# A change to a kernel

A Trainium2 kernel in Tile. Each change is traced through the code before it is run; then its result is given, and at the end why.

## The inputs

From the reference program:

~~~python
D_MODEL = 1024
BATCH = 1
SEQ = 256
DEPTH = 2
PLE_DIM = 256
N_EVEN = (DEPTH + 1) // 2
N_ODD = DEPTH // 2
DA_HEADS = 4
DA_HEAD_DIM = 64
DA_V_DIM = 2 * DA_HEAD_DIM
DA_QK_WIDTH = DA_HEADS * 2 * DA_HEAD_DIM
DA_WIDTH = DA_HEADS * DA_V_DIM
ROPE_THETA = 500000.0
ROT_DIM = DA_HEAD_DIM // 4
Q_BLOCK = 128
SC_WIDTH = 512
SC_WIDTH_CONV = 3
EVEN_IN_WIDTH = 3 * DA_QK_WIDTH // 2 * 2 // 2 * 0 + DA_QK_WIDTH * 2 + DA_WIDTH + 3 * SC_WIDTH
GM_WIDTH = D_MODEL
GM_GROUPS = 8
GM_GROUP_CH = GM_WIDTH // GM_GROUPS
GM_CHUNK = 128
D_FF = 2816
N_EXPERTS = 8
TOP_K = 2
MOE_BLOCK = 256
RMS_EPS = 1e-6
LN_EPS = 1e-5
kernel_name = "hybrid_diffattn_shortconv_gmlp_moe_ple"
_drawn_inputs = setup_inputs
def setup_inputs(seed: int = 0) -> dict:
    key = jax.random.key(seed)
    ks = list(jax.random.split(key, 40))
    cnt = [0]
    def nk():
        cnt[0] += 1
        return ks[cnt[0] - 1]
    def nrm(shape, scale):
        return scale * jax.random.normal(nk(), shape, jnp.float32)
    def gain(shape):
        return 1.0 + nrm(shape, 0.05)
    x = nrm((BATCH, SEQ, D_MODEL), 1.0)
    p = nrm((DEPTH, BATCH, SEQ, PLE_DIM), 1.0)
    positions = (jax.random.randint(nk(), (BATCH, 1), 0, 1024, jnp.int32)
                 + jnp.arange(SEQ, dtype=jnp.int32)[None, :])
    dsc = D_MODEL ** -0.5
    return {
        "x": x,
        "p": p,
        "positions": positions,
        "ln_mix": gain((DEPTH, D_MODEL)),
        "ln_ffn": gain((DEPTH, D_MODEL)),
        "ln_ple": gain((DEPTH, D_MODEL)),
        "a_w_in": nrm((N_EVEN, D_MODEL, EVEN_IN_WIDTH), dsc),
        "a_lambda": nrm((N_EVEN, 4, DA_HEAD_DIM), 0.1),
        "a_subln": gain((N_EVEN, DA_V_DIM)),
        "a_conv_w": nrm((N_EVEN, SC_WIDTH, SC_WIDTH_CONV), SC_WIDTH_CONV ** -0.5),
        "a_w_out": nrm((N_EVEN, DA_WIDTH + SC_WIDTH, D_MODEL), (DA_WIDTH + SC_WIDTH) ** -0.5),
        "ffn_w1": nrm((N_EVEN, D_MODEL, D_FF), dsc),
        "ffn_w3": nrm((N_EVEN, D_MODEL, D_FF), dsc),
        "ffn_w2": nrm((N_EVEN, D_FF, D_MODEL), D_FF ** -0.5),
        "c_w_in": nrm((N_ODD, D_MODEL, 2 * GM_WIDTH), dsc),
        "c_ln_g": gain((N_ODD, GM_WIDTH)),
        "c_ln_b": nrm((N_ODD, GM_WIDTH), 0.02),
        "c_w_s": nrm((N_ODD, GM_GROUPS, GM_CHUNK, GM_CHUNK), GM_CHUNK ** -0.5),
        "c_b_s": 1.0 + nrm((N_ODD, GM_GROUPS, GM_CHUNK), 0.1),
        "c_w_out": nrm((N_ODD, GM_WIDTH, D_MODEL), GM_WIDTH ** -0.5),
        "router_w": nrm((N_ODD, D_MODEL, N_EXPERTS), dsc),
        "moe_w1": nrm((N_ODD, N_EXPERTS, D_MODEL, D_FF), dsc),
        "moe_w3": nrm((N_ODD, N_EXPERTS, D_MODEL, D_FF), dsc),
        "moe_w2": nrm((N_ODD, N_EXPERTS, D_FF, D_MODEL), D_FF ** -0.5),
        "ple_gate": nrm((DEPTH, D_MODEL, D_MODEL), dsc),
        "ple_proj": nrm((DEPTH, PLE_DIM, D_MODEL), PLE_DIM ** -0.5),
        "final_norm": gain((D_MODEL,)),
    }
def setup_inputs(seed=0):
    import zlib
    import numpy as np
    out = dict(_drawn_inputs(seed))
    spreads = {}
    factors = {'ln_ple': 3.459, 'c_ln_b': 4.948, 'c_ln_g': 3.056}
    for name, (base, spread) in spreads.items():
        noise = np.random.default_rng([zlib.crc32(name.encode()), seed]).standard_normal(out[name].shape)
        drawn = base * np.exp(spread * noise) if base else spread * noise
        out[name] = jnp.asarray(drawn.astype(out[name].dtype))
    for name, factor in factors.items():
        out[name] = (out[name] * factor).astype(out[name].dtype)
    return out
~~~

## The kernel

This version passes the check below. Parts that the changes do not touch are left out, as marked.

~~~python
import math
from contextlib import ExitStack
import numpy as np
import concourse.bass as bass
import concourse.tile as tile
from concourse import mybir
from concourse._compat import with_exitstack
F32 = mybir.dt.float32
F32R = mybir.dt.float32r
BF = mybir.dt.bfloat16
I32 = mybir.dt.int32
U32 = mybir.dt.uint32
ET = mybir.EngineType
# ... lines 14 to 17 left out
P = 128
D = 1024
F = 2816
NE = 8
# ... lines 22 to 24 left out
SLICES = [384] * 6 + [256] * 2
SOFF = [sum(SLICES[:i]) for i in range(len(SLICES))]
NSL = len(SLICES)
RAWC = 3072
CVC = 1536
RAWA, RAWB = 4, 3
CVA, CVB = 4, 1
MAIN = [[(0, 512), (512, 512)], [(1024, 512), (1536, 512)], [(2048, 384), (2432, 384)]]
# ... lines 33 to 36 left out
    return sum(w for _, w in parts)
class Stream:
    def __init__(self, nc, raws, cvs, cols=RAWC, fixed=None):
        self.nc, self.raws, self.cvs, self.cols, self.fixed = nc, raws, cvs, cols, fixed
        self.specs, self.loaded, self.n_load = [], [], 0
        self.chunks, self.ready, self.n_conv = [], [], 0
        self.cur, self.pos, self.n_use = None, 0, 0
        self.spare = {}
        self.base, self.ahead, self.parts, self.stop = 0, len(cvs), 1, None
    def add(self, parts, lens):
        i = len(self.specs)
        self.specs.append(parts)
        off = 0
        for n in lens:
            self.chunks.append((i, off, n))
            off += n
    def rows(self, units, cut=0):
# ... lines 54 to 56 left out
        while i < len(units):
# ... lines 58 to 62 left out
            parts, off, a = [], 0, i
# ... lines 64 to 80 left out
    def piece(w, k, m, c0, n):
        return lambda: (w() if callable(w) else w)[k * P:(k + m) * P, c0:c0 + n].rearrange("(k p) f -> p k f", p=P)
# ... lines 83 to 87 left out
    def prefetch(self, most=99):
        depth = len(self.fixed[0]) if self.fixed else sum(n for _, n in self.raws)
        while self.n_load < len(self.specs):
            if self.n_load in self.spare:
                self.loaded.append((self.n_load, self.spare[self.n_load]))
                self.n_load += 1
                continue
            if sum(i not in self.spare for i, _ in self.loaded) >= min(depth, most):
                return
            if self.fixed:
                t = self.fixed[0][self.n_load % depth]
            else:
                q = (self.n_load - self.base - sum(self.base <= i < self.n_load for i in self.spare)) % depth
                pool = self.raws[0][0] if q < self.raws[0][1] else self.raws[1][0]
                t = pool.tile([P, RAWC], F32, tag="raw", name="raw")
            for off, w, m, src in self.specs[self.n_load]:
                self.nc.sync.dma_start(t[:, off:off + w * m].rearrange("p (k f) -> p k f", k=m), src())
            self.loaded.append((self.n_load, [(0, t)]))
            self.n_load += 1
# ... lines 107 to 112 left out
    def convert(self):
        while self.n_conv < min(self.stop or len(self.chunks), self.n_use + self.ahead):
            ti, off, n = self.chunks[self.n_conv]
            idx, raw = self.loaded[0]
            assert idx == ti
            base, raw = [u for u in raw if u[0] <= off][-1]
# ... lines 119 to 122 left out
                hi = cp.tile([P, CVC], F32R, tag="whi", name="whi")
                lo = cp.tile([P, CVC], F32R, tag="wlo", name="wlo")
# ... lines 125 to 134 left out
    def take(self, n):
        if self.cur is None or self.pos == self.cur[2]:
            self.convert()
            self.cur, self.pos = self.ready.pop(0), 0
            self.n_use += 1
        hi, lo, m = self.cur
        o = self.pos
        self.pos += n
        assert self.pos <= m
        return hi[:, o:o + n], lo[:, o:o + n]
@with_exitstack
def decoder_trunk(ctx: ExitStack, tc: tile.TileContext, x, p, positions, ln_mix, ln_ffn, ln_ple, a_w_in,
# ... lines 147 to 150 left out
    V, S, T, G = nc.vector, nc.scalar, nc.tensor, nc.gpsimd
    cst = ctx.enter_context(tc.tile_pool(name="cst", bufs=1))
    smp = ctx.enter_context(tc.tile_pool(name="smp", bufs=4))
    ohp = ctx.enter_context(tc.tile_pool(name="ohp", bufs=2))
    sop = ctx.enter_context(tc.tile_pool(name="sop", bufs=1))
    psp = ctx.enter_context(tc.tile_pool(name="psp", bufs=4, space=PSUM))
    rawp = ctx.enter_context(tc.tile_pool(name="rawp", bufs=RAWA))
    cvp = ctx.enter_context(tc.tile_pool(name="cvp", bufs=CVA))
    t4p = ctx.enter_context(tc.tile_pool(name="t4p", bufs=12))
# ... lines 160 to 163 left out
    fixed = {}
    def t4(shape=(P, 1024), dt=F32, name="t4"):
        if name in fixed:
            return fixed[name]
        return t4p.tile(list(shape), dt, tag="t4", name=name)
# ... lines 169 to 172 left out
    def bank(name="bank", g="B"):
        return psp.tile([P, 512], F32, tag="bank" + g, name=name)
# ... lines 175 to 180 left out
    def gain(src, i, eng=nc.gpsimd):
        t = t4(name="gain")
        eng.dma_start(t, bcast(src, D, i * D))
        return t
    g_row = t4(name="grow")
    nc.sync.dma_start(g_row[0:1], ln_mix[0:1])
    for sl in (slice(0, 512), slice(512, 1024)):
        nc.sync.dma_start(h[:, 0, sl], xs[:, 0, sl])
    st = Stream(nc, [(rawp, RAWA)], [cvp] * CVA + [cvp2] * CVB)
# ... lines 190 to 192 left out
    st.rows([(wi, k, CQK, 1024) for k in range(1, 8)] + [(wi, k, c, 512) for c in (CV, CC, CH, CB) for k in range(8)])
    wo = a_w_out[0]
    st.rows([(wo, k, 0, 1024) for k in (4, 5, 6, 7, 0, 1, 2, 3)])
    pp0, pg0, ci, co = ple_proj[0], ple_gate[0], c_w_in[0], c_w_out[0]
    pp1, pg1 = ple_proj[1], ple_gate[1]
    st.rows([(pp0, k, 0, 1024) for k in range(2)])
# ... lines 199 to 202 left out
    st.rows([(w2f, k, 0, 1024) for k in range(22)])
    st.rows([(pg0, k, 0, 1024) for k in range(8)])
    for c in (1024, 0):
        st.rows([(ci, k, c, 1024) for k in range(8)])
    st.rows([(co, k, 0, 1024) for k in range(8)])
    steps = [(e, s) for e in range(NE) for s in MAIN]
# ... lines 209 to 217 left out
    def down_rows(e, s, n=D):
        f0, nb = first_of(MAIN[s]) // P, wide(MAIN[s]) // P
        return [(m2[e], f0 + j, c, n) for c in range(0, D, n) for j in range(nb)]
    def add_steps():
        st.rows(up_rows(0, 0))
        for e in range(NE):
            st.rows(up_rows(e, 1) + down_rows(e, 0), 0 if e else 3)
            if not e:
                beside.append(len(st.specs) - 1)
# ... lines 227 to 233 left out
    def add_again(stream, e):
        def one(w, k, c, n):
            stream.add([(0, n, 1, stream.piece(w[0, e], k, 1, c, n))], [n])
        for up, down in zip(AGAIN + [[]], [[]] + AGAIN):
# ... lines 238 to 241 left out
            for c0, n in down:
# ... lines 243 to 247 left out
    st.parts = 2
    st.rows([(pp1, k, 0, 1024) for k in range(2)])
    st.rows([(pg1, k, 0, 1024) for k in range(8)])
    st.prefetch(1)
    nc.sync.dma_start(h[:, 1], xs[:, 1])
    st.prefetch(2)
# ... lines 254 to 263 left out
    st.prefetch()
    jp = t4((P, P), name="jp")
    G.iota(jp, pattern=[[1, P]], base=0, channel_multiplier=-1, allow_small_or_imprecise_dtypes=True)
    iota = cst.tile([P, P], F32, name="iota")
    G.iota(iota, pattern=[[1, P]], base=0, channel_multiplier=0, allow_small_or_imprecise_dtypes=True)
    iotah = cst.tile([P, 2, HALF], F32, name="iotah")
    G.iota(iotah, pattern=[[0, 2], [1, HALF]], base=0, channel_multiplier=0, allow_small_or_imprecise_dtypes=True)
    ident = cst.tile([P, P], F32, name="ident")
    V.tensor_scalar(ident, jp, 0.0, None, op0=ALU.is_equal)
    before = cst.tile([P, P], BF, name="before")
    V.tensor_scalar(before, jp, 0.0, None, op0=ALU.is_gt)
    identb = cst.tile([P, P], BF, name="identb")
    V.tensor_scalar(identb, jp, 0.0, None, op0=ALU.is_equal)
    maskb = cst.tile([P, P], BF, name="maskb")
    V.tensor_scalar(maskb, jp, 0.0, -1e30, op0=ALU.is_gt, op1=ALU.mult)
    onesf = t4((1, P), name="onesf")
# ... lines 280 to 285 left out
    euler = cst.tile([P, 1], F32, name="euler")
    V.memset(euler, math.e)
    def rstd_of(ms, eps, m=1, more=()):
        v = sm(m, name="var")
        G.tensor_scalar(v, ms, eps, None, op0=ALU.add)
        for part in more:
            G.tensor_add(v, v, part)
        r = smp.tile([P, m], F32, tag=f"r{m}", name="rstd")
        G.tensor_tensor(r, v, mhalf[:, :m], op=ALU.pow)
        return r
# ... lines 296 to 302 stand in the diff
            self.l = [f((P, 4, 256), F32R, name + "l") for f in al]
        def hi(self, k, tb=None):
            a = self.h[k // 4][:, k % 4]
            return a if tb is None else a[:, tb * P:(tb + 1) * P]
        def lo(self, k, tb=None):
            a = self.l[k // 4][:, k % 4]
            return a if tb is None else a[:, tb * P:(tb + 1) * P]
    hot = [False]
    def urgent(f):
        def run(*a, **k):
            if not hot[0]:
                return f(*a, **k)
            with tc.high_priority(150):
                return f(*a, **k)
        return run
    @urgent
    def mean_sq(tb, dst):
        ms = sm(2, name="ms")
        for i, sl in enumerate(halves()):
            S.activation(dst[:, sl], h[:, tb, sl], AF.Square, scale=D ** -0.5, accum_out=ms[:, i:i + 1])
        return rstd_of(ms[:, 0:1], 1e-6, 1, [ms[:, 1:2]])
    @urgent
# ... lines 325 to 332 stand in the diff
        for tb in range(2):
            T.transpose(b[:, tb * P:(tb + 1) * P], r[tb].to_broadcast([P, P]), ident)
        S.activation(rbc, b[:, :256], AF.Copy)
    def on2(o, a, n=2):
        V.tensor_mul(o, a.rearrange("p (a c) -> p a c", c=256), rbc[:, None, :].to_broadcast([P, n, 256]))
    @urgent
    def transpose_split(tr, src, tb, nblk=8):
        for q in range(nblk // 4):
            b = bank("tp")
            for j in range(4):
                c = (q * 4 + j) * P
                T.transpose(b[:, j * P:(j + 1) * P], src[:, c:c + P], ident)
            bv = b.rearrange("p (a c) -> p a c", a=4)
# ... lines 346 to 360 stand in the diff
        T.matmul(o, ah, bl, start=False, stop=False, **kw)
        T.matmul(o, al, bh, start=False, stop=last, **kw)
    def lin_tok(tr, ks, banks, first=0, last=0, done=None, cuts=(((0, 512), (512, 512)),) * 2):
        todo = [(i, k, hf) for i, k in enumerate(ks) for hf in range(2)]
        n, npc = len(ks), 2 * len(ks)
        groups = ([todo[:first]] if first else []) + [[t] for t in todo[first:npc - last]] \
            + ([todo[npc - last:]] if last else [])
        for gi, grp in enumerate(groups):
            ws = [st.take(512) for _ in grp]
            end = gi == len(groups) - 1
            for tb in range(2):
                for ci, (c0, w) in enumerate(cuts[tb]):
                    o, b = slice(c0 % 512, c0 % 512 + w), banks[tb][ci][:, :w]
                    for (i, k, f), (wh, wl) in zip(grp, ws):
                        if f == c0 // 512:
                            mm3(b, tr.hi(k, tb), tr.lo(k, tb), wh[:, o], wl[:, o], i == 0, i == n - 1)
                    if end and done:
                        done(tb, slice(c0, c0 + w), b)
    def feat_piece(tr, k, wh, wl, nb, banks, col0, first, last):
        for j in range(nb):
            c = col0 + j * 256
            o = banks[c // 512][:, c % 512:c % 512 + 256]
            a, b = wh[:, j * P:(j + 1) * P], wl[:, j * P:(j + 1) * P]
            kw = dict(skip_group_check=True)
            T.matmul(o, a, tr.hi(k), start=first and c % 512 == 0, stop=False, **kw)
            T.matmul(o, a, tr.lo(k), start=False, stop=False, **kw)
            T.matmul(o, b, tr.hi(k), start=False, stop=last, **kw)
    def residual(r=None):
        @urgent
        def done(tb, sl, b):
            hs = h[:, tb, sl]
            if r is None:
                V.tensor_add(hs, b, hs)
            else:
                V.scalar_tensor_tensor(hs, b, r[tb], hs, op0=ALU.mult, op1=ALU.add)
        return done
    def load_p(i):
        pt = t4((P, 2, 256), name="pin")
        nc.gpsimd.dma_start(pt, p[i, 0].rearrange("(t p) d -> p t d", p=P))
        return pt
    def ple_t(pt):
        pT = t4((P, 2, 2, 256), F32R, "pT")
        b = bank("pT")
        for tb in range(2):
            for j in range(2):
                T.transpose(b[:, j * 256 + tb * P:j * 256 + (tb + 1) * P], pt[:, tb, j * P:(j + 1) * P], ident)
        bv = b.rearrange("p (a c) -> p a c", a=2)
        S.activation(pT[:, 0], bv, AF.Copy)
        V.tensor_sub(pT[:, 1], bv, pT[:, 0].bitcast(F32))
# ... lines 410 to 415 stand in the diff
            for hf in range(2):
                b = bank("pp", grp)
                for k in range(2):
                    mm3(b, pT[:, 0, k, ts], pT[:, 1, k, ts], *ws[k][hf], k == 0, k == 1)
                S.activation(pps[tb][:, hf * 512:(hf + 1) * 512], b, AF.Copy)
        return pps
    def finish():
        for tb in range(2):
            nc.sync.dma_start(out[0].rearrange("(t p) d -> p t d", p=P)[:, tb], h[:, tb])
    gb = [bank("gb") for _ in range(2)]
    for b, sl in zip(gb, halves()):
        T.matmul(b, onesf, g_row[0:1, sl], start=True, stop=True)
    hT, r_mix0 = norm_T(gb, "hT")
    across(r_mix0)
    r8 = cst.tile([P, 2], F32, name="r8")
    for tb in range(2):
        G.tensor_scalar(r8[:, tb:tb + 1], r_mix0[tb], 0.125, None, op0=ALU.mult)
    hot[0] = True
    cat = Tr("cat")
    qk = [t4(name="qk") for _ in range(2)]
    vv = t4((P, 2, 512), name="v")
    bk = [[bank("qkp", "A") for _ in range(2)] for _ in range(2)]
    lin_tok(hT, range(8), bk, 4, 6)
    for tb in range(2):
        for hf in range(2):
            S.activation(qk[tb][:, hf * 512:(hf + 1) * 512], bk[tb][hf], AF.Copy,
                         scale=r8[:, tb:tb + 1] if hf == 0 else r_mix0[tb])
# ... lines 443 to 450 left out
    V.tensor_scalar(kk, ang, 1.0 / (2 * math.pi), MAGIC, op0=ALU.mult, op1=ALU.add)
    V.tensor_scalar(kk, kk, MAGIC, None, op0=ALU.subtract)
# ... lines 453 to 455 left out
    for c in (c1, c2, c3):
        V.scalar_tensor_tensor(ang, kk, -c, ang, op0=ALU.mult, op1=ALU.add)
# ... lines 458 to 460 left out
    S.activation(sin, ang, AF.Sin)
    S.activation(cos, ang, AF.Sin, scale=0.5)
    V.tensor_mul(cos, cos, cos)
    V.tensor_scalar(cos, cos, -2.0, 1.0, op0=ALU.mult, op1=ALU.add)
    lam = cst.tile([P, 1], F32, name="lam")
    ls = cst.tile([P, 2], F32, name="ls")
    junk = t4(name="junk")
    for i in range(2):
        V.scalar_tensor_tensor(junk[:, :64], lam_in[:, i * 128:i * 128 + 64], 1.0,
                               lam_in[:, i * 128 + 64:i * 128 + 128], op0=ALU.mult, op1=ALU.mult,
                               accum_out=ls[:, i:i + 1])
    S.activation(ls, ls, AF.Exp)
# ... lines 473 to 475 left out
    V.tensor_scalar(nlam, lam, lam_init, -1.0, op0=ALU.add, op1=ALU.mult)
    V.tensor_scalar(subl, subl, 1.0 - lam_init, None, op0=ALU.mult)
    qT = t4((P, 4, 256), name="qT")
    kT = t4((P, 4, 256), name="kT")
    def attn_pre():
        for tb in range(2):
# ... lines 482 to 484 left out
            r = t4((P, 4, 16, 8), name="rope")
# ... lines 486 to 493 left out
            for hf, dst in ((0, qT), (1, kT)):
                b = bank("qkT")
                for j in range(4):
                    c = hf * 512 + j * P
                    T.transpose(b[:, j * P:(j + 1) * P], qk[tb][:, c:c + P], ident)
                S.activation(dst[:, :, tb * P:(tb + 1) * P], b.rearrange("p (a c) -> p a c", a=4), AF.Copy)
            yield
    wT = [t4((P, 4, 256), name="wTs") for _ in range(2)]
    sums = [cst.tile([P, 2, 4], F32, name=f"sums{i}") for i in range(2)]
    def attn_unit(qb, hd):
# ... lines 504 to 509 left out
        nm = sm(2, name="nm")
# ... lines 511 to 523 left out
        S.activation(wT[qb][:, hd, :n], b[:, :n], AF.Copy)
    def attn_pv(qb):
        o = bank("pv")
# ... lines 527 to 535 left out
        ms = sm(4, name="ms4")
        ot = t4(name="ot")
        for hd in range(4):
            S.activation(ot[:, 512:512 + P], o[:, hd * P:(hd + 1) * P], AF.Square, scale=rn[:, hd:hd + 1],
                         accum_out=ms[:, hd:hd + 1])
        r = rstd_of(ms, 1e-6, 4)
        G.tensor_mul(r, r, r0)
# ... lines 543 to 545 left out
        b = bank("oT")
# ... lines 547 to 550 left out
        S.activation(hi, bv, AF.Copy, scale=subl)
# ... lines 552 to 565 left out
    vb = [bank("vp", "A") for _ in range(2)]
    for k in range(8):
        wh, wl = st.take(512)
        for tb in range(2):
            mm3(vb[tb], hT.hi(k, tb), hT.lo(k, tb), wh, wl, k == 0, k == 7)
        if k % 2:
            hook()
    for tb in range(2):
        S.activation(vv[:, tb], vb[tb], AF.Copy, scale=r_mix0[tb])
    def feat512(evac):
        bks = [bank("fp", "A") for _ in range(2)]
        for k in range(8):
            wh, wl = st.take(512)
            feat_piece(hT, k, wh, wl, 4, bks, 0, k == 0, k == 7)
# ... lines 580 to 583 left out
    def half(t, i):
        return t[:, 2 * i:2 * i + 2].rearrange("p a c -> p (a c)")
    cg = t4((P, 4, 256), name="cg")
    cv = t4((P, 4, 256), name="cv")
    def c_in(i, b):
        on2(cg[:, 2 * i:2 * i + 2], b)
    def conv_in(i, b):
        V.tensor_mul(half(cg, i), b, half(cg, i))
        on2(cg[:, 2 * i:2 * i + 2], half(cg, i))
        for j in (2 * i, 2 * i + 1):
            V.tensor_scalar(cv[:, j], cg[:, j], cw[:, j, 2:3], None, op0=ALU.mult)
            V.scalar_tensor_tensor(cv[:, j, 1:], cg[:, j, :255], cw[:, j, 1:2], cv[:, j, 1:],
                                   op0=ALU.mult, op1=ALU.add)
            V.scalar_tensor_tensor(cv[:, j, 2:], cg[:, j, :254], cw[:, j, 0:1], cv[:, j, 2:],
                                   op0=ALU.mult, op1=ALU.add)
        on2(cv[:, 2 * i:2 * i + 2], half(cv, i))
    def conv_out(i, b):
        V.tensor_mul(half(cv, i), b, half(cv, i))
        S.activation(half(cat.h[1], i), half(cv, i), AF.Copy)
        V.tensor_sub(half(cat.l[1], i), half(cv, i), half(cat.h[1], i).bitcast(F32))
    feat512(c_in)
    feat512(conv_in)
    feat512(conv_out)
    for _ in ag:
        pass
    g_ffn0 = gain(ln_ffn, 0)
    pT0 = ple_t(load_p(0))
    bk = [[bank("op", "A") for _ in range(2)] for _ in range(2)]
# ... lines 612 to 637 stand in the diff
            for hs in halves():
                o = gts[tb][:, hs]
                if tb:
                    V.tensor_scalar(o, o, fs[tb], None, op0=ALU.mult)
                else:
                    S.activation(o, o, AF.Copy, scale=fs[tb])
                nc.sync.dma_start(out[0].rearrange("(t p) d -> p t d", p=P)[:, tb, hs], o)
        cuts = [((0, 512), (512, 512))] * 2
# ... lines 646 to 652 stand in the diff
    for s in range(NSL):
        nb = SLICES[s] // P
        ab = [bank("ap", "A") for _ in range(2)]
        b3 = [bank("b3p") for _ in range(2)] if nb == 3 else [bank("b3p")]
        if nb == 2:
            ab = ab[:1]
        for bks in (ab, b3):
            for k in range(8):
                wh, wl = st.take(SLICES[s])
                feat_piece(hT, k, wh, wl, nb, bks, 0, k == 0, k == 7)
        gt = t4((P, 4, 256), name="sil")
        for i in range(len(ab)):
            n = min(2, nb - 2 * i)
            f0 = SOFF[s] // P + 2 * i
            sl = gt[:, 2 * i:2 * i + n].rearrange("p a c -> p (a c)")
            on2(gt[:, 2 * i:2 * i + n], ab[i][:, :n * 256], n)
            S.activation(sl, sl, AF.Silu)
            V.tensor_mul(sl, b3[i][:, :n * 256], sl)
            for j in range(n):
                S.activation(gT.hi(f0 + j), gt[:, 2 * i + j], AF.Copy)
                V.tensor_sub(gT.lo(f0 + j), gt[:, 2 * i + j], gT.hi(f0 + j).bitcast(F32))
    g_ple0 = gain(ln_ple, 0)
    bk = [[bank("f2", "A") for _ in range(2)] for _ in range(2)]
    lin_tok(gT, range(22), bk, 0, 6, residual(r_ffn0))
    if stop == "ffn0":
        return finish()
    g_mix1 = gain(ln_mix, 1)
    ws = tb4((P, 8, P), name="ws")
    nc.gpsimd.dma_start(ws, c_w_s[0].rearrange("g t s -> t g s"))
    bs = tb4((P, 8, P), name="bs")
    nc.gpsimd.dma_start(bs, bcast(c_b_s, 1024).rearrange("p (g t) -> p g t", g=8))
    g_ln = gain(c_ln_g, 0)
    b_ln = gain(c_ln_b, 0)
    G.affine_select(ws, ws, pattern=[[0, 8], [-1, P]], compare_op=ALU.is_ge, fill=0.0, base=0,
                    channel_multiplier=1)
    wsT = tb4((P, 8, P), name="wsT")
    for q in range(2):
        b = bank("wsT")
        for j in range(4):
            T.transpose(b[:, j * P:(j + 1) * P], ws[:, q * 4 + j], ident)
        S.activation(wsT[:, q * 4:q * 4 + 4].rearrange("p a c -> p (a c)"), b, AF.Copy)
    ple(g_ple0, pps)
    if stop == "ple0":
        return finish()
    hT, r_mix1 = norm_T(g_mix1, "hT")
    across(r_mix1)
    bk = [[bank("vvp", "A") for _ in range(2)] for _ in range(2)]
    vn = []
    def vdone(tb, sl, b):
        hf = sl.start // 512
        if hf == 0:
            vn.append((t4(name="vvn"), sm(2, name="s2")))
        t, s2 = vn[tb]
        S.activation(t[:, hf * 512:(hf + 1) * 512], b, AF.Gelu, scale=r_mix1[tb], accum_out=s2[:, hf:hf + 1])
        if hf == 0:
# ... lines 708 to 710 left out
        V.tensor_scalar(nmu, nmu, -1.0 / D, None, op0=ALU.mult)
        nms = sm(name="nms")
        V.tensor_scalar(nms, nmu, D ** -0.5, None, op0=ALU.mult)
        ss = sm(name="ssv")
        junk = t4(name="junk")
        S.activation(junk, t, AF.Square, bias=nms, scale=D ** -0.5, accum_out=ss)
        r = rstd_of(ss, 1e-5)
        V.tensor_scalar(t, t, nmu, r, op0=ALU.add, op1=ALU.mult)
        V.tensor_mul(t, t, g_ln)
        V.tensor_add(t, t, b_ln)
    lin_tok(hT, range(8), bk, 4, 6, vdone)
    ub = [bank("up") for _ in range(4)]
    for k in range(8):
        for hf in range(2):
            wh, wl = st.take(512)
            feat_piece(hT, k, wh, wl, 4, ub[hf * 2:hf * 2 + 2], 0, k == 0, k == 7)
    uT = [tb4((P, 4, 256), name="uT") for _ in range(2)]
    for i in range(4):
        o = uT[i // 2][:, (i % 2) * 2:(i % 2) * 2 + 2]
        on2(o, ub[i])
        S.activation(o, o, AF.Gelu)
    sg = Tr("sg")
    for i in range(4):
        b = bank("sgp")
# ... lines 735 to 739 left out
        tmp = t4((P, 2, 2, P), name="sgt")
# ... lines 741 to 748 left out
    st.stop = moe_chunk
    bk = [[bank("cop", "A") for _ in range(2)] for _ in range(2)]
# ... lines 751 to 755 left out
    rawp2 = ctx.enter_context(tc.tile_pool(name="rawp2", bufs=RAWB, reuse_waits="tile"))
    gp = ctx.enter_context(tc.tile_pool(name="gp", bufs=1, reuse_waits="tile"))
    st.raws, st.cvs, st.base, st.parts = [(rawp, RAWA), (rawp2, RAWB)], [cvp] * CVA, moe_tile, 1
    assert st.n_conv == moe_chunk
    st.prefetch()
    st.stop, st.ahead = None, CVA - 1
    st.convert()
    st.ahead = CVA
# ... lines 764 to 766 left out
    hT = [t4((P, 8, P), name="hgT") for _ in range(2)]
    sums = [sm(2, name="ms") for _ in range(2)]
    r_ffn1 = [None, None]
    order = tc.manual_schedule(engines={ET.DVE, ET.Activation, ET.Pool})
    order.__enter__()
    def square(tb, i):
        sl = halves()[i]
        S.activation(hT[tb].rearrange("p a c -> p (a c)")[:, sl], h[:, tb, sl], AF.Square, scale=D ** -0.5,
                     accum_out=sums[tb][:, i:i + 1])
# ... lines 776 to 792 left out
    def split_hn(tb, i):
        sl, r = halves()[i], r_ffn1[tb]
# ... lines 795 to 816 left out
    for tb in range(2):
# ... lines 818 to 824 left out
    A = cst.tile([P, 2, NE], BF, name="A")
# ... lines 826 to 834 left out
    rank = cst.tile([P, 2, NE], F32, name="rank")
# ... lines 836 to 848 left out
        for tb in range(2):
# ... lines 850 to 857 left out
    def places():
        key, pos, big = [cst.tile([P, NE], F32, name=nm) for nm in ("key", "pos", "big")]
        sel = cst.tile([P, N1, N1], F32, name="sel")
        tmp = cst.tile([P, 2, N1, N1], F32, name="tmp")
        V.scalar_tensor_tensor(key, cnt, float(NE), iota[:, :NE], op0=ALU.mult, op1=ALU.add)
# ... lines 863 to 865 left out
        V.reduce_sum(r, sel, axis=AX.X)
        V.memset(big[:, 0:1], 1.0)
        V.tensor_scalar(big[:, 1:], r, float(len(SMALL)), None, op0=ALU.is_ge)
        V.tensor_scalar(r, r, 2.0, None, op0=ALU.mult)
        V.scalar_tensor_tensor(r, big[:, 1:], 1.0 - 2 * len(SMALL), r, op0=ALU.mult, op1=ALU.add)
# ... lines 871 to 877 left out
        for dst, src in ((rankp, rank), (Gtp, Gt)):
# ... lines 879 to 881 left out
        V.tensor_scalar(big, big, float(CAP - HALF), float(HALF), op0=ALU.mult, op1=ALU.add)
        V.tensor_sub(rank2, rank, big[:, None].to_broadcast([P, 2, NE]))
# ... lines 884 to 887 left out
    def prep(es, rk, ctxs):
        ne = len(es)
        so = fixed["so"] if "so" in fixed else sop.tile([P, 2, 2, P], F32R, tag="so", name="so")
        def col(main, placed, tb, i):
            if rk is rank2 or i == 0:
                return main[:, tb, i:i + 1]
            return placed[:, tb, i - 1:i]
        for tb in range(2):
            for i, e in enumerate(es):
                lanes = iotah.rearrange("p a c -> p (a c)") if small(rk, e) else iota
                V.tensor_scalar(so[:, tb, i], lanes, col(rk, rankp, tb, e), None, op0=ALU.is_equal)
        xg = [[t4((P, 8, P), F32R, f"xg{i}{a}") for a in range(2)] for i in range(ne)]
        for i, e in enumerate(es):
            ctxs[e] = dict(x=[[xg[i][a][:, k] for k in range(8)] for a in range(2)], y=None, small=small(rk, e))
        def gather(q, a):
            src, b, n = (hnh, hnl)[a], bank("xgp"), ne * P
            for j in range(2):
                k = q * 2 + j
                for tb in range(2):
                    T.matmul(b[:, j * n:(j + 1) * n], src[tb][:, k * P:(k + 1) * P],
                             so[:, tb, :ne].rearrange("p a c -> p (a c)"), start=j == 0 and tb == 0,
                             stop=tb == 1, skip_group_check=True)
            bv = b[:, :2 * n].rearrange("p (j i c) -> p i j c", j=2, i=ne)
            for i in range(ne):
                S.activation(xg[i][a][:, 2 * q:2 * q + 2], bv[:, i], AF.Copy)
        def gates(i):
            b = bank("gp")
            for tb in range(2):
                T.transpose(b[:, tb * P:(tb + 1) * P], so[:, tb, i].bitcast(F32), ident)
            for tb in range(2):
                T.matmul(b[:, 256:257], so[:, tb, i].bitcast(F32), col(Gt, Gtp, tb, es[i]), start=False,
                         stop=tb == 1, skip_group_check=True)
            gs = fixed["gs"] if "gs" in fixed else ohp.tile([P, 256], F32R, tag="gs", name="gs")
            S.activation(gs, b[:, :256], AF.Copy)
            gg = fixed["gg"] if "gg" in fixed else ohp.tile([P, 1], F32, tag="gg", name="gg")
            V.tensor_copy(gg, b[:, 256:257])
            ctxs[es[i]].update(gs=gs, gg=gg)
        qa = [(q, a) for a in range(2) for q in range(4)] if rk is rank and es[0] == 0 else \
            [(q, a) for q in range(4) for a in range(2)]
        return [lambda q=q, a=a: gather(q, a) for q, a in qa], [lambda i=i: gates(i) for i in range(ne)]
    def small(rk, e):
        return rk is rank and e in SMALL
    def mtile(name, shape, dt):
        return fixed[name] if name in fixed else gp.tile(shape, dt, tag=name, name=name)
    def up(c, s, stream, mid=()):
        g = t4(name="g")
        for nm in ("a", "b"):
            o = [bank(nm, "A") for _ in s]
            for k in range(8):
                for (_, w), ob in zip(s, o):
                    wh, wl = stream.take(w)
                    mm3(ob[:, :w], c["x"][0][k], c["x"][1][k], wh, wl, k == 0, k == 7)
            for (c0, w), ob in zip(s, o):
                sl = slice(c0 - first_of(s), c0 - first_of(s) + w)
                if nm == "a":
                    S.activation(g[:, sl], ob[:, :w], AF.Silu)
                else:
                    V.tensor_mul(g[:, sl], ob[:, :w], g[:, sl])
# ... lines 946 to 953 stand in the diff
            for j in range(w // P):
                T.transpose(b[:, j * P:(j + 1) * P], g[:, c0 + j * P:c0 + (j + 1) * P], ident)
            if half:
                bv = b[:, :w].rearrange("p (j i c) -> p i j c", i=2, c=HALF)
                tv = t[:, 0, c0:c0 + w].rearrange("p (j i c) -> p i j c", i=2, c=HALF)
                S.activation(tv[:, 0], bv[:, 0], AF.Copy)
                V.tensor_sub(tv[:, 1], bv[:, 1], tv[:, 0].bitcast(F32))
                continue
            S.activation(t[:, 0, c0:c0 + w], b[:, :w], AF.Copy)
            V.tensor_sub(t[:, 1, c0:c0 + w], b[:, :w], t[:, 0, c0:c0 + w].bitcast(F32))
        return t
    def down(c, s, t, stream, jobs=(), done=None):
        if c["y"] is None:
            c["y"] = [bank("y") for _ in range(2)]
        nb, jobs = wide(s) // P, list(jobs)
        todo = [(j, hf) for hf in range(2) for j in range(nb)] if done else [(j, hf) for j in range(nb) for hf in range(2)]
# ... lines 970 to 981 stand in the diff
                jobs.pop(0)()
        for f in jobs:
            f()
    def yevac(c, hf):
        t = c["yt", hf] = t4((P, 2, 512), F32R, "y")
        S.activation(t[:, 0], c["y"][hf], AF.Copy, scale=c["gg"])
        V.scalar_tensor_tensor(t[:, 1], c["y"][hf], c["gg"], t[:, 0].bitcast(F32), op0=ALU.mult, op1=ALU.subtract)
    def combine(c, hf):
        t, sl = c["yt", hf], halves()[hf]
        bs = [bank("cb") for _ in range(2)]
        for tb, b in enumerate(bs):
            for i in range(2):
                T.matmul(b, c["gs"][:, tb * P:(tb + 1) * P], t[:, i], start=i == 0, stop=i == 1)
        for tb, b in enumerate(bs):
            V.tensor_add(h[:, tb, sl], b, h[:, tb, sl])
    def first(steps, rk):
        e0 = steps[0][0]
        ctxs = {}
        gather, gates = prep([e0], rk, ctxs)
        if rk is rank:
# ... lines 1002 to 1009 left out
        return ctxs
    def experts(steps, rk, stream, ctxs, jobs):
        e0, last = steps[0][0], steps[-1][0]
        prev, done = None, None
        for e, s in steps:
            end = (e, s) == steps[-1]
            g = up(ctxs[e], s, stream, [lambda hf=hf, c=done: combine(c, hf) for hf in range(2)] if done else ())
            done = None
            at = (e, [u for x, u in steps if x == e].index(s))
            work = jobs.pop(at, [])
            if s is steps[-1][1] and e != last and (e - e0) % 2 == 0:
                gather, gates = prep((e + 1, e + 2)[:last - e], rk, ctxs)
# ... lines 1022 to 1027 stand in the diff
                if ps is steps[-1][1]:
# ... lines 1029 to 1035 stand in the diff
            down(ctxs[pe], ps, pt, stream)
            for hf in range(2):
# ... lines 1038 to 1055 stand in the diff
    def tail_gf():
# ... lines 1057 to 1071 stand in the diff
                st2 = Stream(nc, [], [None], 512, (raws, cvf))
                es = [(e, s) for s in AGAIN]
# ... lines 1074 to 1083 stand in the diff
_OUTS = [((1, 256, 1024), 'float32')]
def kernel(**inputs):
    import concourse.bacc as _bacc
    from concourse.bass_utils import run_bass_kernel_spmd as _run
    nc = _bacc.Bacc("TRN2", target_bir_lowering=False, num_devices=1)
    arrays, args = {}, []
    for name in _INS:
        a = np.ascontiguousarray(inputs[name])
        arrays[f"in_{name}_dram"] = a
        args.append(nc.dram_tensor(f"in_{name}_dram", a.shape, mybir.dt.from_np(a.dtype),
                                   kind="ExternalInput").ap())
    for i, (shape, dtype) in enumerate(_OUTS):
        args.append(nc.dram_tensor(f"out_{i}_dram", shape, mybir.dt.from_np(np.dtype(dtype)),
# ... lines 1097 to 1101 left out
~~~

## The check

Each version is built for the chip and then run in the instruction-level simulator with its race detector on. The run must end, and the outputs must be finite and agree with the reference within bounds. A version can fail by a data race, a semaphore race, a deadlock, NaN or inf, wrong values, a read of memory that it has not written, or a refusal by the build. The simulator fills memory that was never written with NaN and refuses most reads of bytes that still belong to an earlier tile. Tile gives a tile its slot at its first write; tiles of one tag take their slots in the order in which the code first writes them, while other ready work may be reordered; a deadlock over slots is found when the kernel is built. The race detector takes semaphore waits and drains, with what follows from them, as order. Queue order serves between TensorE's matmuls and transposes, except in the row-tile case below; on another engine it does not order a compute instruction's write after an earlier compute instruction's read, whatever the distance. It also counts as data races, when nothing orders them, two engines on one PSUM bank and 32-partition quadrant, reads included; two matmuls from different row tiles of one tiling mode into one bank and quadrant; and two Pool instructions in which different Q7 cores both read or both write the same 16 partitions, the cores being counted from each operand's start partition. A wait on an engine's compute instruction covers its earlier compute instructions. Most reads of SBUF or PSUM bytes last written under another tensor's name are refused, padding included.

## Change 1, to the kernel above

~~~diff
--- before.py
+++ after.py
@@ -296,7 +296,11 @@
     def halves():
         return [slice(0, 512), slice(512, 1024)]
     class Tr:
-        def __init__(self, name, nb=8, small=0):
+        def __init__(self, name, nb=8, small=0, parts=None):
+            if parts:
+                self.h, self.l = [[t[:, i * 1024:(i + 1) * 1024].rearrange("p (a c) -> p a c", a=4) for i in range(2)]
+                                  for t in parts]
+                return
             nt = (nb + 3) // 4
             al = [tb4] * (nt - small) + [t4] * small
             self.h = [f((P, 4, 256), F32R, name + "h") for f in al]
@@ -325,8 +329,8 @@
     def gained(tb, g, dst):
         for i, sl in enumerate(halves()):
             V.tensor_mul(dst[:, sl], h[:, tb, sl], g[i] if isinstance(g, list) else g[:, sl])
-    def rstds():
-        junk = t4(name="sq")
+    def rstds(junk=None):
+        junk = t4(name="sq") if junk is None else junk
         return [mean_sq(tb, junk) for tb in range(2)]
     def across(r):
         b = bank("rb")
@@ -346,15 +350,15 @@
             hi = tr.h[q][:, :, tb * P:(tb + 1) * P]
             S.activation(hi, bv, AF.Copy)
             V.tensor_sub(tr.l[q][:, :, tb * P:(tb + 1) * P], bv, hi.bitcast(F32))
-    def norm_T(g, name, mid=None):
-        tr, extra = Tr(name), None
+    def norm_T(g, name, mid=None, tr=None, junk=None):
+        tr, extra = tr or Tr(name), None
         for tb in range(2):
             hg = t4(name="hg")
             gained(tb, g, hg)
             transpose_split(tr, hg, tb)
             if tb == 0 and mid:
                 extra = mid()
-        r = rstds()
+        r = rstds(junk)
         return (tr, r, extra) if mid else (tr, r)
     def mm3(o, ah, al, bh, bl, first, last, **kw):
         T.matmul(o, ah, bh, start=first, stop=False, **kw)
@@ -410,6 +414,18 @@
         return pT
     def ple_p(pT, grp="B"):
         pps = [t4(name="pps") for _ in range(2)]
+        if grp is None:
+            bs = [[bank("pp", "A") for _ in range(2)] for _ in range(2)]
+            for k in range(2):
+                for hf in range(2):
+                    w = st.take(512)
+                    for tb in range(2):
+                        ts = slice(tb * P, (tb + 1) * P)
+                        mm3(bs[tb][hf], pT[:, 0, k, ts], pT[:, 1, k, ts], *w, k == 0, k == 1)
+            for tb in range(2):
+                for hf in range(2):
+                    S.activation(pps[tb][:, hf * 512:(hf + 1) * 512], bs[tb][hf], AF.Copy)
+            return pps
         ws = [[st.take(512) for _ in range(2)] for _ in range(2)]
         for tb in range(2):
             ts = slice(tb * P, (tb + 1) * P)
@@ -612,26 +628,31 @@
     lin_tok(cat, (4, 5, 6, 7, 0, 1, 2, 3), bk, 0, 6, residual())
     if stop == "mix0":
         return finish()
-    def ple(g, pps, pT=None, gf=None):
-        if pT is not None:
-            hT, r, pps = norm_T(g, "hT", lambda: ple_p(pT))
+    def ple(g, pps, gf=None, ends=None):
+        if gf is None:
+            hT, r = norm_T(g, "hT")
         else:
-            hT, r = norm_T(g, "hT")
+            m, *parts = [rawp2.tile([P, RAWC], dt, tag="raw", name="end") for dt in (F32, F32R, F32R)]
+            gts, junk = [m[:, :D], m[:, D:2 * D]], m[:, 2 * D:]
+            hT, r = norm_T(g, "hT", None, Tr("hT", parts=parts), junk)
         bk = [[bank("pg", "A") for _ in range(2)] for _ in range(2)]
-        gts = [t4(name="gate") for _ in range(2)]
+        if gf is None:
+            gts = [t4(name="gate") for _ in range(2)]
         parts, fs = [[], []], [None, None]
         @urgent
         def done(tb, sl, b):
             gt = gts[tb][:, sl]
             S.activation(gt, b, AF.Sigmoid, scale=r[tb])
             V.tensor_mul(gt, gt, pps[tb][:, sl])
-            V.tensor_add(h[:, tb, sl], h[:, tb, sl], gt)
             if gf is None:
+                V.tensor_add(h[:, tb, sl], h[:, tb, sl], gt)
                 return
+            hn = pps[tb][:, sl]
+            V.tensor_add(hn, h[:, tb, sl], gt)
             ms = sm(1, name="ms")
-            S.activation(pps[tb][:, sl], h[:, tb, sl], AF.Square, scale=D ** -0.5, accum_out=ms)
+            S.activation(junk[:, sl], hn, AF.Square, scale=D ** -0.5, accum_out=ms)
             parts[tb].append(ms)
-            (G if sl.stop - sl.start == 512 else V).tensor_mul(gt, h[:, tb, sl], gf[:, sl])
+            (G if sl.stop - sl.start == 512 else V).tensor_mul(gt, hn, gf[:, sl])
             if sl.stop < D:
                 return
             fs[tb] = rstd_of(parts[tb][0], 1e-6, 1, parts[tb][1:])
@@ -646,7 +667,7 @@
         if gf is not None:
             cuts[1] = ((0, 512), (512, 256), (768, 256))
             bk[1].append(bank("pg"))
-        lin_tok(hT, range(8), bk, 4, 6 if gf is None else 8, done, cuts)
+        lin_tok(hT, range(8), bk, *(ends or (4, 6 if gf is None else 8)), done, cuts)
     hT, r_ffn0, pps = norm_T(g_ffn0, "hT", lambda: ple_p(pT0))
     across(r_ffn0)
     gT = Tr("gT", 22, 4)
@@ -946,8 +967,8 @@
             for f in mid if nm == "a" else ():
                 f()
         return g
-    def turn(g, s, half=False):
-        t = mtile("gTe", [P, 2, 1024], F32R)
+    def turn(g, s, half=False, own=False):
+        t = t4((P, 1, 1024), F32R, "gTo") if own else mtile("gTe", [P, 2, 1024], F32R)
         for (c0, w) in s:
             c0 -= first_of(s)
             b = bank("gTp")
@@ -970,12 +991,12 @@
         for j, hf in todo:
             wh, wl = stream.take(512)
             start, end = first_of(s) == 0 and j == 0, first_of(s) + wide(s) == F and j == nb - 1
-            th, tl = t[:, 0, j * P:(j + 1) * P], t[:, 1, j * P:(j + 1) * P]
+            th = t[:, 0, j * P:(j + 1) * P]
             if c["small"]:
                 T.matmul(c["y"][hf], th, wh, start=start, stop=False)
                 T.matmul(c["y"][hf], th, wl, start=False, stop=end)
             else:
-                mm3(c["y"][hf], th, tl, wh, wl, start, end)
+                mm3(c["y"][hf], th, t[:, 1, j * P:(j + 1) * P], wh, wl, start, end)
             if done and j == nb - 1:
                 done(hf)
             if jobs and hf:
@@ -1022,6 +1043,11 @@
                 work = gather + work
                 for i, f in enumerate(gates):
                     jobs.setdefault((e + 1 + i, 1), []).append(f)
+            own = end and not stream.fixed
+            if own:
+                assert ctxs[e]["small"]
+                early = []
+                work = [lambda: early.append(turn(g, s, True, True))] + work
             if prev is not None:
                 pe, ps, pt = prev
                 down(ctxs[pe], ps, pt, stream, work)
@@ -1029,7 +1055,7 @@
                     done = ctxs.pop(pe)
                     for hf in range(2):
                         yevac(done, hf)
-            t = (urgent(turn) if end and not stream.fixed else turn)(g, s, ctxs[e]["small"])
+            t = early[0] if own else turn(g, s, ctxs[e]["small"])
             prev = (e, s, t)
         pe, ps, pt = prev
         if stream.fixed:
@@ -1038,18 +1064,15 @@
                 yevac(ctxs[pe], hf)
                 combine(ctxs[pe], hf)
             return
-        down(ctxs[pe], ps, pt, stream, (), urgent(lambda hf: yevac(ctxs[pe], hf)))
-        for hf in range(2):
-            urgent(combine)(ctxs[pe], hf)
+        down(ctxs[pe], ps, pt, stream, (), lambda hf: yevac(ctxs[pe], hf))
+        order.__exit__(None, None, None)
+        with tc.high_priority(150):
+            for hf in range(2):
+                combine(ctxs[pe], hf)
     ctxs = first(steps, rank)
     places()
     st.set_aside(beside[0], [t4(name="spare") for _ in range(3)])
-    tail, again = {}, {}
-    def again_tiles():
-        gr = t4((P, 2, 512), name="gr")
-        again.update({f"xg0{a}": t4((P, 8, P), F32R) for a in range(2)})
-        again.update(g=gr[:, 0], raw2=gr[:, 1], cvo=t4((P, 2, 512), F32R, "cvo"),
-                     so=sop.tile([P, 2, 2, P], F32R, tag="so", name="so2"))
+    tail = {}
     def tail_loads():
         tail["p"] = load_p(1)
         tail["g"] = gain(ln_ple, 1)
@@ -1057,15 +1080,22 @@
         tail["gf"] = gain(final_norm, 0)
     def tail_p():
         tail["pT"] = ple_t(tail["p"])
-    experts(steps, rank, st, ctxs, {(NE - 1, 2): [again_tiles, tail_loads, tail_p, tail_gf]})
-    order.__exit__(None, None, None)
+    experts(steps, rank, st, ctxs, {(NE - 1, 2): [tail_loads, tail_p, tail_gf]})
+    if stop == "moe":
+        return finish()
+    ple(tail["g"], ple_p(tail["pT"], "A"), tail["gf"])
     most = nc.values_load(over_i[0:1, NE:NE + 1], min_val=0, max_val=256)
-    fixed.update(again)
-    gy = mtile("gTe", [P, 2, 1024], F32R)
-    fixed.update(gTe=gy[:, :, :384], y=gy[:, :, 512:], gs=ohp.tile([P, 256], F32R, tag="gs", name="gs2"),
-                 gg=ohp.tile([P, 1], F32, tag="gg", name="gg2"))
-    raws, cvf = [again["raw2"]], (again["cvo"][:, 0], again["cvo"][:, 1])
+    def ring(tag):
+        if tag == "raw":
+            return rawp.tile([P, RAWC], F32, tag=tag, name="raw2")
+        return cvp.tile([P, CVC], F32R, tag=tag, name=tag + "2")
     with tc.If(most > 0):
+        raws, cvf = [ring("raw")[:, :512]], (ring("whi"), ring("wlo"))
+        gy = mtile("gTe", [P, 2, 1024], F32R)
+        fixed.update({f"xg0{a}": ring(nm)[:, :D].rearrange("p (k c) -> p k c", c=P) for a, nm in enumerate(("whi", "wlo"))})
+        fixed.update(g=ring("raw")[:, :D], gTe=gy[:, :, :384], y=gy[:, :, 512:],
+                     so=sop.tile([P, 2, 2, P], F32R, tag="so", name="so2"),
+                     gs=ohp.tile([P, 256], F32R, tag="gs", name="gs2"), gg=ohp.tile([P, 1], F32, tag="gg", name="gg2"))
         for e in range(NE):
             more = nc.values_load(over_i[0:1, e:e + 1], min_val=0, max_val=256)
             with tc.If(more > 0):
@@ -1074,10 +1104,15 @@
                 add_again(st2, e)
                 st2.prefetch()
                 experts(es, rank2, st2, first(es, rank2), {})
-    fixed.clear()
-    if stop == "moe":
-        return finish()
-    ple(tail["g"], None, tail["pT"], tail["gf"])
+        fixed.clear()
+        st = Stream(nc, [], [None], 512, (raws, cvf))
+        for w, n in ((pp1, 2), (pg1, 8)):
+            for k in range(n):
+                for c in (0, 512):
+                    st.add([(0, 512, 1, st.piece(w, k, 1, c, 512))], [512])
+        st.prefetch()
+        pps = ple_p(ple_t(load_p(1)), None)
+        ple(gain(ln_ple, 1), pps, gain(final_norm, 0), (0, 0))
 _INS = ['x', 'p', 'positions', 'ln_mix', 'ln_ffn', 'ln_ple', 'a_w_in', 'a_lambda', 'a_subln', 'a_conv_w',
         'a_w_out', 'ffn_w1', 'ffn_w3', 'ffn_w2', 'c_w_in', 'c_ln_g', 'c_ln_b', 'c_w_s', 'c_b_s', 'c_w_out',
         'router_w', 'moe_w1', 'moe_w3', 'moe_w2', 'ple_gate', 'ple_proj', 'final_norm']
~~~

### Trace

1. Hunks in order.
 - `Tr` gains `parts`: two lists of `[P,4,256]` views over given tiles.
 - `rstds` and `norm_T` accept a junk buffer and a ready `tr`.
 - `ple_p` gains a `grp is None` branch with four "A" banks and streamed takes.
 - `ple` takes three `rawp2` tiles (tag "raw", 3 slots) when `gf` is given, writes the sum into `pps` instead of `h`, and passes `ends`.
 - `turn` gains `own`, a t4 tile `[P,1,1024]`. `down` indexes `t[:, 1]` only when not small.
 - `experts` runs the last turn as a job of the preceding `down`, and closes `order` itself.
 - `again_tiles` goes. The last `ple` runs before `tc.If(most > 0)`, and is repeated inside it with ring tiles and a new `st`.

2. `Tr(parts=...)`: for hi, `t[:, 0:1024]` and `t[:, 1024:2048]` become `p 4 256`, inside RAWC=3072. `hi(k)` uses `self.h[k // 4]`, with k up to 7 giving index 1. The tiles are F32R, which is what `transpose_split` writes and matmul reads. `m, *parts` is rebound later by `parts, fs = ...`, but the `Tr` is already built. The shapes agree.

3. Is every byte of the end tiles written before it is read? hi and lo columns 0..2047 are written by `transpose_split`: q=0,1 and tb=0,1 cover all. Tile m: gts are 0..1023 and 1024..2047, written by the Sigmoid per cut; junk is 2048..3071, write-only. No stale read is found.

4. Can the end tiles deadlock with the stream? The `raw` slots of rawp2 number 3. After `ple_p`, the remaining stream is pg1: eight rows of 1024. Three rows fill a 3072 tile, and the specs are 2, 3 and 3 rows. Chunks seem to be up to CVC=1536, two per full spec; the body of `rows` is left out. With CVA=4 slots, four chunks can be converted before any pg1 matmul, and these cover specs 0 and 1. Spec 2 may stay raw and hold one rawp2 slot. Its conversion needs the matmul on chunk 0, which needs hi and lo of hT.

5. Which end tile is written last decides this. First writes in code order: `norm_T` calls `transpose_split` (ACT writes hi, DVE writes lo), and only then `rstds(junk)` writes m. Hence hi and lo need two slots and m the third. The matmuls need only hi and lo; `r` and the gates are needed in `done`. With one rawp2 slot held by spec 2, hi and lo get the other two, matmuls run, chunk 0 is freed, spec 2 converts, and m receives its slot. The Square waiting for m may be passed by conversions, because `order.__exit__` has already ended manual scheduling. The cycle does not close, given 1536-wide chunks.

6. Take order. Stream tail: down(7,2), pp1 (k, two halves), pg1. `ple_p(tail["pT"], "A")` is evaluated before `ple`, takes four pieces of pp1, and then `lin_tok` takes 16 of pg1. This is the same order as when `ple_p` ran as `mid`.

7. Own turn. `assert ctxs[e]["small"]` needs 7 in SMALL. From `places`: positions are 2r for r<L, and 2r+1-2L otherwise, with r in 0..6. They fill 0..6 only with L=4, where the small ones are 0,2,4,6, giving experts 1,3,5,7 after the shift by one. The assert holds.
 The job list at (7,2) is [turn, tail_loads, tail_p, tail_gf]. `down` of (7,1) has nb=4 and pops at each hf=1, four pops. `early[0]` exists afterwards. The turned tile is `[P,1,1024]`; the half branch writes only `t[:, 0]`, and the small `down` reads only `th`. With w=384, j=3, i=2, c=64: all 384 columns are written, for both pieces.

8. t4 slots (12) at the end: xg pair, g, gTo, p, g gain, gf, pT make 8; y adds 2, giving 10; pps adds 2, giving 12; hg then follows on freed xg, g, p and gTo. Four `again` tiles are gone, so pressure falls. Placement of hnh/hnl is left out, but the old version held the four extra tiles beside the same tail.

9. PSUM: "A" gets four pp, then four pg, over 4 slots, each pp freed by its Copy. "B" has y×2 with gTp and the pT bank, then cb×2, tp, and the extra pg bank. Inside the If, the `None` branch holds four A banks, filled with start at k=0 and stop at k=1, then evacuated before pg. No allocation needs five at once.

10. `done`: DVE reads pps for the gate product, then writes it through `hn`; ACT squares hn into junk; Pool or DVE forms `gt = hn*gf`. All are SBUF tiles, legal for Pool. Tile puts in the waits for the same-tile hazards. `pps[tb][:, sl]` is not read again later except as hn. `h` stays unmodified, which the repeat in the If relies on: `combine` adds overflow to h, then the recomputation starts from correct h.

11. Manual schedule exit. The non-fixed path of `experts` runs once and exits `order` after the last `down`; the fixed path returns before it, so no double exit. `combine` of the last expert is traced before `ple` reads h.

12. The If body. `ring("raw")` twice of 4 slots, `ring("whi")` and `ring("wlo")` twice of 4; gTe, so, gs, gg are within their pools. `fixed` views: xg00/xg01 `[P,8,128]` F32R, g `[P,1024]`, y `[P,2,512]`. `fixed.clear()` precedes the repeated `ple`. The new `st` rebinds the same function variable, so `lin_tok` and `ple_p` take from it. Adds: pp1 4 specs, pg1 16 specs, k then half, matching takes. How the fixed branch of `convert` slices cvf, now 1536 wide instead of 512, is left out; `take` slices to 512.

13. `ends=(0,0)`: `todo[0:16]` becomes 16 groups of one; the last group calls `done` for all cuts, tb 0 two and tb 1 three, each after its own bank met its k=7. First-half banks received stop at group 14. Banks `banks[1][2]` exist through the append.

14. Output is written twice when the If is taken, on the same DRAM regions. Tile orders DRAM tensor accesses by its tracked WAW dependencies, and the second value is the wanted one. When it is not taken, no overflow exists and the first output is complete.

15. Weighing: no certain fault was found. The riskiest new access is the rawp2 end tiles beside the unconverted pg1 raw tile. It is closed by `rstds(junk)` coming after `transpose_split`, leaving m as the third first write. Residual doubt lies in the unseen chunk lengths and the fixed conversion. The forecast is that the version passes.

Verdict before the run: it passes the check (chance of passing: 75 in 100).

### Result

The version passed the check. It also gave the right result on a Trainium2 chip.

## Why change 1 passed

A near version deadlocked:

~~~text
DeadlockException: Deadlock detected!
Tile whi_10561 (needed by I-10563, InstActivation from kernel.py::128) is waiting for a slot of tag 'whi' (without tag= or offset=, a tile's tag is its name) of pool 'cvp' (bufs=4); all of that tag's slots are held by whi_10422, whi_10454, whi_10458, whi_10557.
Tile hg_10515 (needed by I-10516, InstTensorTensor from kernel.py::327) is waiting for a slot of tag 't4' of pool 't4p' (bufs=12); all of that tag's slots are held by gain_10337, gain_10363, hTh_10494, hTh_10495, hTl_10496, hTl_10497, hnh_4114, hnh_4115, hnl_4116, hnl_4117, pps_10452, pps_10453.
[cut]
~~~

From that version to this one:

~~~diff
--- before.py
+++ after.py
@@ -297,5 +297,9 @@
         return [slice(0, 512), slice(512, 1024)]
     class Tr:
-        def __init__(self, name, nb=8, small=0):
+        def __init__(self, name, nb=8, small=0, parts=None):
+            if parts:
+                self.h, self.l = [[t[:, i * 1024:(i + 1) * 1024].rearrange("p (a c) -> p a c", a=4) for i in range(2)]
+                                  for t in parts]
+                return
             nt = (nb + 3) // 4
             al = [tb4] * (nt - small) + [t4] * small
@@ -326,6 +330,6 @@
         for i, sl in enumerate(halves()):
             V.tensor_mul(dst[:, sl], h[:, tb, sl], g[i] if isinstance(g, list) else g[:, sl])
-    def rstds():
-        junk = t4(name="sq")
+    def rstds(junk=None):
+        junk = t4(name="sq") if junk is None else junk
         return [mean_sq(tb, junk) for tb in range(2)]
     def across(r):
@@ -347,6 +351,6 @@
             S.activation(hi, bv, AF.Copy)
             V.tensor_sub(tr.l[q][:, :, tb * P:(tb + 1) * P], bv, hi.bitcast(F32))
-    def norm_T(g, name, mid=None):
-        tr, extra = Tr(name), None
+    def norm_T(g, name, mid=None, tr=None, junk=None):
+        tr, extra = tr or Tr(name), None
         for tb in range(2):
             hg = t4(name="hg")
@@ -355,5 +359,5 @@
             if tb == 0 and mid:
                 extra = mid()
-        r = rstds()
+        r = rstds(junk)
         return (tr, r, extra) if mid else (tr, r)
     def mm3(o, ah, al, bh, bl, first, last, **kw):
@@ -626,8 +630,13 @@
         return finish()
     def ple(g, pps, gf=None, ends=None):
-        hT, r = norm_T(g, "hT")
+        if gf is None:
+            hT, r = norm_T(g, "hT")
+        else:
+            m, *parts = [rawp2.tile([P, RAWC], dt, tag="raw", name="end") for dt in (F32, F32R, F32R)]
+            gts, junk = [m[:, :D], m[:, D:2 * D]], m[:, 2 * D:]
+            hT, r = norm_T(g, "hT", None, Tr("hT", parts=parts), junk)
         bk = [[bank("pg", "A") for _ in range(2)] for _ in range(2)]
-        gts = [t4(name="gate") for _ in range(2)]
-        junk = None if gf is None else t4(name="sq")
+        if gf is None:
+            gts = [t4(name="gate") for _ in range(2)]
         parts, fs = [[], []], [None, None]
         @urgent
~~~

The easiest break was slot pressure in `t4p` (bufs=12) during the last `ple`. It now runs before `tc.If(most > 0)`. `hnh` and `hnl` (four tiles) stay held, since `gather` in the If still reads them. The two gains and two `pps` make eight.

In the near version, `norm_T(g, "hT")` put the four `hTh`/`hTl` tiles into t4. The message lists exactly those twelve as holders, with `hg_10515` waiting for a thirteenth slot. The waiting `hg` is likely the second token block's, since hT already holds slots. Without it hT is incomplete, so the second token block's `pg` matmuls cannot run. The four `whi` tiles are then not released and `whi_10561` waits too, likely a consequence rather than a separate cause. Two `gate` tiles and two `sq` tiles (one in `rstds`, one in `ple`) would have asked for t4 slots later.

Here `m, *parts = [rawp2.tile(...)]` with `Tr("hT", parts=parts)` and `junk` moves hT, gates and scratch into `rawp2`. That leaves eight long holders plus `hg`. `rawp2` has three slots. hi and lo are first written by `transpose_split`, and `m` only by `rstds(junk)`. A raw weight tile still held there would thus delay `m`, not the matmuls. The slot rule comes from the stated check and the message; the counts come from the code.

The trace in hindsight. Step 5, with steps 3 and 4, closed the `rawp2` side. The t4 side, where the near version died, was closed only loosely.
Step 8 is false: "make 8", then "giving 12", leaves out the four `hnh`/`hnl` tiles that the message places in t4. With them the first list is already 12, and y and pps fit as `xg`, `g` and `p` are freed. The step excused the gap by "Placement of hnh/hnl is left out".
Step 7 is false: "`down` of (7,1) has nb=4". `MAIN[1]` is 1024 wide, so nb=8; the four jobs still run.
Steps 4 and 12 rested on the left-out `rows` and `convert` bodies. The pass settles that the build finds no slot cycle and that the checked run raised no fault.

To carry over. When a stage is moved ahead of a conditional that still reads earlier tiles, count those kept tiles among the holders of the tag, and see that any pool borrowed for relief gives its scarce slots to what the next matmuls need first.
